# A change to a kernel

A Trainium2 kernel in Tile. Each change is traced through the code before it is run; then its result is given, and at the end why.

## The inputs

From the reference program:

~~~python
D_MODEL = 1024
BATCH = 1
SEQ = 4096
DEPTH = 1
DEC_BATCH = 1
DEC_SEQ = 64
PAST_LEN = 1024
CHUNK = 64
D_MIX = 2 * D_MODEL
D_A = D_MIX // 2
GMLP_HEADS = 8
GMLP_HEAD_DIM = D_A // GMLP_HEADS
GMLP_CHUNK = 128
D_B = D_MIX - D_A
SSM_HEAD_DIM = 64
SSM_HEADS = D_B // SSM_HEAD_DIM
SSM_GROUPS = 2
SSM_STATE = 128
GN = SSM_GROUPS * SSM_STATE
CONV_W = 4
CONV_DIM = D_B + 2 * GN
SSD_CHUNK = CHUNK
D_IN_PROJ = 3 * D_A + D_B + CONV_DIM + SSM_HEADS
SPLITS = (D_A, 2 * D_A, 3 * D_A, 3 * D_A + D_B, 3 * D_A + D_B + CONV_DIM)
EPS = 1e-5
kernel_name = "hybrid_gmlp_ssd_streaming_step"
_first_inputs = setup_inputs
_narrow_inputs = setup_inputs
~~~

The reference program's inputs, by name, type and shape:

~~~text
x_prompt: float32 [1, 4096, 1024]
x_sample: float32 [1, 64, 1024]
state_ssm: float32 [1, 1, 16, 64, 128]
state_conv: float32 [1, 1, 3, 1536]
norm_in_w: float32 [1, 1024]
w_in: float32 [1, 1024, 5648]
gmlp_ln_w: float32 [1, 1024]
gmlp_ln_b: float32 [1, 1024]
gmlp_ws: float32 [1, 8, 128, 128]
gmlp_bs: float32 [1, 8, 128]
conv_w: float32 [1, 4, 1536]
conv_b: float32 [1, 1536]
dt_bias: float32 [1, 16]
a_log: float32 [1, 16]
d_skip: float32 [1, 16]
ssm_norm_w: float32 [1, 1024]
w_out: float32 [1, 2048, 1024]
norm_f_w: float32 [1024]
~~~

## The kernel

This version passes the check below. Parts that the changes do not touch are left out, as marked.

~~~python
from contextlib import ExitStack
import concourse.bass as bass
import concourse.tile as tile
from concourse import mybir
from concourse.masks import make_identity
from concourse._compat import with_exitstack
F32 = mybir.dt.float32
F32R = mybir.dt.float32r
AF = mybir.ActivationFunctionType
ALU = mybir.AluOpType
PSUM = bass.MemoryType.PSUM
DRAM = bass.MemoryType.DRAM
P = 128
EPS = 1e-5
ADD, SUB = ALU.add, ALU.subtract
# ... lines 16 to 19 left out
HEADS = 16
HD = 64
GROUPS = 2
NST = 128
CONV = DB + 2 * GROUPS * NST
CT = CONV // P
# ... lines 26 to 28 left out
SB = 6
# ... lines 30 to 37 left out
def bc(ap, axis, shape):
    return ap.unsqueeze(axis).to_broadcast(shape)
# ... lines 40 to 68 left out
):
# ... lines 70 to 82 left out
    keep = ctx.enter_context(tc.tile_pool(name="keep", bufs=1))
    dram = ctx.enter_context(tc.tile_pool(name="dram", bufs=1, space=DRAM))
    ab, where = [], {}
    for bi, chunks in enumerate(blocks):
        n = chunks[-1][0] + chunks[-1][1]
        ab.append(dram.tile([2 * D, n], F32, tag=f"ab{bi}", name=f"ab{bi}"))
        for off, L, gc, smp in chunks:
            where[gc] = (bi, off)
    ident = keep.tile([P, P], F32, tag="ident", name="ident")
    make_identity(nc, ident)
# ... lines 93 to 97 left out
    NPR = 8 + 8 + 4 * CT + CT + 8 + 8
    prm = keep.tile([P, NPR], F32, tag="prm", name="prm")
    LNW, LNB, CW, CB, SNW, DSK = 0, 8, 16, 16 + 4 * CT, 16 + 5 * CT, 24 + 5 * CT
    def rsqrt_mean(out, ss, scale):
        dve.tensor_scalar(out, ss, scale, EPS, ALU.mult, ALU.add)
        pool.tensor_tensor(out, out, mhalf[: out.shape[0]].to_broadcast(list(out.shape)), ALU.pow)
    late = []
    def phase1(p2):
# ... lines 106 to 119 left out
        wk = right(est, "wk", 2)
# ... lines 121 to 134 left out
        dtb = cst.tile([P, HEADS], F32, tag="dtb", name="dtb")
        ab_ = cst.tile([P, HEADS], F32, tag="ab_", name="ab_")
# ... lines 137 to 149 left out
        def save_conv(nm, dst, tag="x"):
            row = wk.tile([P, P], F32, tag=tag, name="crow", padded_shape=[P, D], bufs=4)
            t = wk.tile([P, 3, CT], F32, tag="cvo", name="cvo", bufs=1)
            dve.tensor_copy(t, carry[nm].rearrange("p c k -> p k c"))
            pt = psf()
            pe.transpose(pt[: 3 * CT, :P], t.rearrange("p k c -> p (k c)"), ident)
# ... lines 156 to 158 left out
        def save_state(dst):
            t = wk.tile([P, 8, P], F32, tag="x", name="sto", bufs=4)
            for q in range(2):
                pt = ps4()
                for i in range(4):
                    j = 4 * q + i
                    pe.transpose(
                        pt[:, i, :], S[:, j // 4, 2 * (j % 4) : 2 * (j % 4) + 2, :].rearrange("p h d -> p (h d)"), ident
# ... lines 167 to 171 left out
        def fetch_state(src):
            t = wk.tile([P, 8, P], F32, tag="x", name="sti", bufs=4)
            sp.dma_start(t, src[0, 0].rearrange("h p n -> (h p) n").rearrange("(j q) n -> q j n", q=P))
            return t
        def set_state(t):
            for q in range(2):
                pt = ps4()
                for i in range(4):
                    pe.transpose(pt[:, i, :], t[:, 4 * q + i, :], ident)
# ... lines 181 to 206 left out
        class Operands:
# ... lines 208 to 220 left out
            def fetch(self, n=99):
                while self.cols and n:
# ... lines 223 to 232 left out
                    if u[0] == "v":
                        if spare:
                            t = wk.tile([P, 4 * WGD], F32, tag="acb", name="wa12")
# ... lines 236 to 251 left out
                    if spare:
                        raw[n1] = wk.tile([P, h], F32, tag="ea", name="wa11")
                        raw[n2] = wk.tile([P, h], F32, tag="xdt", name="wa12")
# ... lines 255 to 339 left out
        def halves(chunks):
            return [(off, L, gc, smp) for off, L, gc, smp in chunks]
        def xrows(chunks, kh, T, tag="acb"):
# ... lines 343 to 346 left out
            def load(ci):
                off, L, gc, smp = chunks[ci]
                t = wk.tile([P, D], F32, tag=tag, name="xt", padded_shape=[P, 4 * WGD])
# ... lines 350 to 354 left out
            def norm(ci):
                off, L, gc, smp = chunks[ci]
                t = held[ci]
                if kh == 0:
                    sq = wk.tile([P, D], mybir.dt.bfloat16, tag="xh", name="sqj", bufs=1)
                    ss = wk.tile([P, 1], F32, tag="ss1", name="ss1", bufs=4)
                    act.activation(sq[:L], t[:L], AF.Square, accum_out=ss[:L])
                    rsqrt_mean(rsx[:L, ci : ci + 1], ss[:L], 1.0 / D)
                dve.tensor_scalar(t[:L, : D // 2], t[:L, : D // 2], rsx[:L, ci : ci + 1], None, ALU.mult)
            def turn(ci):
                off, L, gc, smp = chunks[ci]
                t = held.pop(ci)
                pt = ps4()
                for i in range(4):
                    pe.transpose(pt[:, i, :L], t[:L, i * P : (i + 1) * P], ident[:L, :L])
                for i in range(4):
                    k = 4 * kh + i
                    act.activation(xq[:, k, off : off + L], pt[:, i, :L], AF.Copy, scale=nwt[:, k : k + 1])
# ... lines 373 to 381 left out
        def right_operands(start=False):
# ... lines 383 to 385 left out
            sl = [slice(2 * i, 2 * i + 2) for i in range(2)]
# ... lines 387 to 415 left out
        def last_operands():
            T = sum(c[1] for c in blocks[-1])
# ... lines 418 to 424 left out
            return [lambda i=i: split(slice(2 * i, 2 * i + 2)) for i in range(4)]
# ... lines 426 to 458 left out
        def rows0_norm(ci):
            t = rows0[ci]
            sq = wk.tile([P, D], mybir.dt.bfloat16, tag="xh", name="sqj", bufs=1)
            ss = wk.tile([P, 1], F32, tag="ss1", name="ss1", bufs=4)
            act.activation(sq, t, AF.Square, accum_out=ss)
            rsqrt_mean(rsx[:, ci : ci + 1], ss, 1.0 / D)
            dve.tensor_scalar(t, t, rsx[:, ci : ci + 1], None, ALU.mult)
        def rows0_turn(ci, kh):
            t, xq = rows0[ci], xq_view(TS)
            pt = ps4()
            for i in range(4):
                k = 4 * kh + i
                pe.transpose(pt[:, i, :], t[:, k * P : (k + 1) * P], ident)
            for i in range(4):
                k = 4 * kh + i
                o = xq[:, k, ci * P : (ci + 1) * P]
                if kh:
                    dve.tensor_scalar(o, pt[:, i, :], nwt[:, k : k + 1], None, ALU.mult)
                else:
                    act.activation(o, pt[:, i, :], AF.Copy, scale=nwt[:, k : k + 1])
# ... lines 479 to 495 left out
            sp.dma_start(ab_, a_log[0].partition_broadcast(P))
            sp.dma_start(
                crow[: 3 * CT, :], state_conv[0, 0].rearrange("k c -> (k c)").rearrange("(r q) -> r q", q=P)
            )
            for hq in range(2):
                sp.dma_start(wsl[hq], gmlp_ws[0, 4 * hq : 4 * hq + 4].rearrange("h t s -> t h s"))
                sp.dma_start(
                    bsb[hq], gmlp_bs[0, 4 * hq : 4 * hq + 4].rearrange("h t -> (h t)").partition_broadcast(P)
                )
        def vectors():
            dve.tensor_copy(drow, bc(dsm, 2, [8, 2, HD]))
            pt = psf()
            pe.transpose(pt[:, :DSK], prow[:DSK, :], ident[:DSK, :DSK])
            pe.transpose(pt[:, DSK:NPR], drow.rearrange("j t q -> j (t q)"), ident[:8, :8])
            dve.tensor_copy(prm, pt[:, :NPR])
            act.activation(ab_, ab_, AF.Exp)
            dve.tensor_scalar(ab_, ab_, -1.0, None, ALU.mult)
            pt = psf()
            pe.transpose(pt[:, : 3 * CT], crow[: 3 * CT, :], ident[: 3 * CT, : 3 * CT])
            dve.tensor_copy(
                carry["s"].rearrange("p c k -> p k c"), pt[:, : 3 * CT].rearrange("p (k c) -> p k c", k=3)
            )
        def mixing_weights(hq):
            dve.memset(wsl[hq][0:64, :, 64:P], 0.0)
            pt = ps4()
            for i in range(4):
                pe.transpose(pt[:, i, :], wsl[hq][:, i, :], ident)
            dve.tensor_copy(wst[:, 4 * hq : 4 * hq + 4, :], pt)
        def mixing_bias(hq):
            pt = ps4()
            pe.matmul(pt, ones, wst[:, 4 * hq : 4 * hq + 4, :], start=True, stop=True)
            for i in range(4):
                h = 4 * hq + i
                dve.scalar_tensor_tensor(
                    bT[:, h, :], pt[:, i, :], prm[:, LNB + h : LNB + h + 1], bsb[hq][:, i * P : (i + 1) * P],
                    ALU.mult, ALU.add,
                )
        for ci in range(3):
            rows0_load(ci)
        ops.fetch(1)
        for ci in range(3, SB):
            rows0_load(ci)
        ops.fetch()
        parameters()
        dve.memset(carry["p"], 0.0)
        dve.memset(S, 0.0)
        ro = right_operands(True)
        for ci in range(3):
            rows0_norm(ci)
        ops.ahead(1)
        for ci in range(3):
            rows0_turn(ci, 0)
        run(ro[1])
        for ci in range(3):
            rows0_turn(ci, 1)
        ops.ahead()
        run(ro[2])
        turns0 = [[lambda ci=ci, kh=kh: rows0_turn(ci, kh) for kh in range(2)] for ci in range(SB)]
        hooks = {
            0: ([lambda ci=ci: rows0_norm(ci) for ci in (3, 4, 5)] + turns0[3], turns0[4]),
            1: (turns0[5] + ro["T1"] + ro["T2"] + ro["T4"] + ro[4], []),
            2: (ro[6] + ro["T3"], []),
            3: (ro[7], []),
            4: (ro[5], []),
            5: (ro[3], []),
        }
        pend = []
        class Block:
            def __init__(self, bi):
                self.bi, self.chunks = bi, blocks[bi]
                self.C = len(self.chunks)
                self.T = self.chunks[-1][0] + self.chunks[-1][1]
                self.full = [c for c in self.chunks if c[1] == P]
# ... lines 569 to 575 stand in the diff
                off, L, gc, smp = self.chunks[ci]
                mv = wk.tile([P, 2], F32, tag="mv", name="mv")
                dve.bn_aggr(mv[:L], self.bst[:L, ci].rearrange("p a b -> p (a b)"))
                rs = wk.tile([P, 1], F32, tag="rs1", name="rs1", bufs=4)
                rsqrt_mean(rs[:L], mv[:L, 1:2], 1.0)
                dve.tensor_scalar(rows, rows, mv[:L, 0:1], rs[:L, 0:1], ALU.subtract, ALU.mult)
            def mix(self, h):
                full = len(self.full)
                cgroups = [list(range(i, min(i + 4, full))) for i in range(0, full, 4)]
                if full < self.C:
                    cgroups.append([self.C - 1])
                V = self.V(h)
                for cg in cgroups:
                    L = self.chunks[cg[0]][1]
                    n = len(cg)
                    pt = ps4()
                    for i, ci in enumerate(cg):
                        pe.matmul(pt[:, i, :L], V[:L, ci, :], wst[:L, h, :L], start=True, stop=True)
                    dve.scalar_tensor_tensor(
                        V[:, cg[0] : cg[0] + n, :L],
                        pt[:, :n, :L],
                        prm[:, LNW + h : LNW + h + 1],
                        bc(bT[:, h, :L], 1, [P, n, L]),
                        ALU.mult,
                        ALU.add,
                    )
            def decay(self):
                C, dtr, chunks = self.C, self.dtr, self.chunks
                CH = C * HEADS
                f = lambda t: t[:, :C].rearrange("p c h -> p (c h)")
                t0, t1, t2 = (
                    wk.tile([P, SB, HEADS], F32, tag=("cbm", "bth", "btl")[i], name=f"sp{i}", bufs=1)
                    for i in range(3)
                )
                x_, a_, b_, c_ = f(dtr), f(t0), f(t1), f(t2)
                def one():
                    dve.scalar_tensor_tensor(a_, x_, -1.0, x_, ALU.mult, ALU.min)
                    act.activation(a_, a_, AF.Exp)
                def two():
                    dve.tensor_scalar(b_, a_, 2.0, None, ALU.add)
                    dve.reciprocal(b_, b_)
                    dve.tensor_tensor(a_, a_, b_, ALU.mult)
                    dve.tensor_tensor(b_, a_, a_, ALU.mult)
                    dve.tensor_scalar(c_, b_, 1.0 / 15, 1.0 / 13, ALU.mult, ALU.add)
                def three():
                    for m in (11, 9, 7, 5, 3, 1):
                        dve.tensor_tensor(c_, c_, b_, ALU.mult)
                        dve.tensor_scalar(c_, c_, 1.0 / m, None, ALU.add)
                def four():
                    dve.tensor_tensor(c_, c_, a_, ALU.mult)
                    dve.tensor_scalar(c_, c_, 2.0, None, ALU.mult)
                    dve.scalar_tensor_tensor(x_, x_, 0.0, c_, ALU.max, ALU.add)
                    dve.tensor_tensor(t0[:, :C], dtr[:, :C], bc(ab_, 1, [P, C, HEADS]), ALU.mult)
                    if chunks[-1][3] and chunks[-1][1] < P:
                        dve.memset(t0[chunks[-1][1] :, C - 1, :], 0.0)
# ... lines 631 to 640 stand in the diff
                return [one, two, three, four, cumsum, spread]
            def ssd_fetch(self, ci, gi):
                acb = wk.tile([P, 8, P], F32, tag="acb", name="acb")
                r0 = ci * HEADS + 8 * gi
                sp.dma_start(
                    acb.rearrange("p h t -> p (h t)"),
                    self.acd[r0 : r0 + 8, :].rearrange("h t -> (h t)").partition_broadcast(P),
                )
                self.sh[ci, gi] = {"acb": acb}
            def ssd_shared(self, ci):
                off, L, gc, smp = self.chunks[ci]
                cs = slice(off, off + L)
                xb = self.xb
                pcb = ps4()
                for gi in range(GROUPS):
                    pe.matmul(pcb[:L, gi, :L], xb(8 + gi)[:, cs], xb(10 + gi)[:, cs], start=True, stop=True)
                    pe.transpose(pcb[:L, 2 + gi, :], xb(8 + gi)[:, cs], ident)
                self.sh[ci] = {"pcb": pcb}
            def ssd_shared2(self, ci):
                off, L, gc, smp = self.chunks[ci]
                s = self.sh[ci]
                pcb = s.pop("pcb")
                cbm = wk.tile([P, GROUPS, P], F32, tag="cbm", name="cbm", bufs=1)
                dve.tensor_tensor(cbm[:L, :, :L], pcb[:L, 0:2, :L], bc(triu[:L, :L], 1, [L, 2, L]), ALU.mult)
                bth = wk.tile([P, GROUPS, P], F32R, tag="bth", name="bth", bufs=1)
                btl = wk.tile([P, GROUPS, P], F32R, tag="btl", name="btl", bufs=1)
                act.copy(bth[:L], pcb[:L, 2:4, :])
                dve.tensor_tensor(btl[:L], pcb[:L, 2:4, :], bth[:L].bitcast(F32), ALU.subtract)
                s["cbm"], s["bt"] = cbm, (bth, btl)
            def ssd_decay(self, ci, gi):
# ... lines 671 to 680 stand in the diff
                    act.activation(
# ... lines 682 to 698 stand in the diff
                dve.tensor_tensor(M[:L, :, :L], M[:L, :, :L], bc(cbm[:L, gi, :L], 1, [L, 8, L]), ALU.mult)
            def ssd_x(self, ci, gi):
                off, L, gc, smp = self.chunks[ci]
                cs = slice(off, off + L)
                px = ps4()
                for i in range(4):
                    pe.transpose(px[:L, i, :], self.xb(4 * gi + i)[:, cs], ident)
# ... lines 706 to 711 stand in the diff
                xdt = wk.tile([P, 8, HD], F32, tag="xdt", name="xdt")
                dve.tensor_tensor(
                    xdt[:L],
                    px[:L].rearrange("p a (b c) -> p (a b) c", b=2),
                    bc(self.dtr[:L, ci, h0 : h0 + 8], 2, [L, 8, HD]),
# ... lines 717 to 722 stand in the diff
                s = self.sh[ci, gi]
                M, xdt = s["acb"], s["xdt"]
                py = ps4()
                for i in range(8):
                    e = i % 2
                    pe.matmul(py[64 * e : 64 * e + 64, i // 2, :L], xdt[:L, i, :], M[:L, i, :L], start=True, stop=True)
                po = ps4()
                for j in range(4):
                    pe.matmul(
                        po[:, j, :L],
                        S[:, gi, 2 * j : 2 * j + 2, :].rearrange("p h d -> p (h d)"),
                        self.xb(10 + gi)[:, cs],
                        start=True,
                        stop=True,
                    )
                s["py"], s["po"] = py, po
            def ssd_xd(self, ci, gi):
                off, L, gc, smp = self.chunks[ci]
                s = self.sh[ci, gi]
                xdt, dte = s["xdt"], s["dte"]
                dve.tensor_tensor(xdt[:L], xdt[:L], bc(dte[:L, 0, :], 2, [L, 8, HD]), ALU.mult)
                xh = wk.tile([P, 8, HD], F32R, tag="xh", name="xh", bufs=1)
                act.copy(xh[:L], xdt[:L])
                s["xh"] = xh
            def ssd_y2(self, ci, gi):
                off, L, gc, smp = self.chunks[ci]
                s = self.sh[ci, gi]
                ea = s["ea"]
                dve.tensor_tensor(ea[:, :, :L], s.pop("po")[:, :, :L], ea[:, :, :L], ALU.mult)
                dve.tensor_tensor(ea[:, :, :L], s.pop("py")[:, :, :L], ea[:, :, :L], ALU.add)
            def ssd_xl(self, ci, gi):
                off, L, gc, smp = self.chunks[ci]
                s = self.sh[ci, gi]
# ... lines 756 to 769 stand in the diff
                bth, btl = self.sh[ci]["bt"]
                pst = pss.tile([P, 8, HD], F32, tag="ss", name="pst")
                pe.matmul(pst, bth[:L, gi, :], s["xh"][:L], start=True, stop=False)
                pe.matmul(pst, bth[:L, gi, :], s["xl"][:L], start=False, stop=False)
                pe.matmul(pst, btl[:L, gi, :], s["xh"][:L], start=False, stop=True)
                s["pst"] = pst
            def ssd_state2(self, ci, gi):
                s = self.sh.pop((ci, gi))
                dve.tensor_tensor(S[:, gi], S[:, gi], bc(s["dte"][:, 1, :], 2, [P, 8, HD]), ALU.mult)
                dve.tensor_tensor(S[:, gi], S[:, gi], s["pst"], ALU.add)
            def ssd_steps(self, before=None, after=None):
                us = [(ci, gi) for ci in range(self.C) for gi in range(GROUPS)]
                out = []
                add = lambda f, *a: out.append(lambda: f(*a))
                add(self.ssd_fetch, *us[0])
                add(self.ssd_shared, 0)
                add(self.ssd_fetch, *us[1])
                add(self.ssd_decay, *us[0])
                add(self.ssd_m, *us[0])
                add(self.ssd_x, *us[0])
                add(self.ssd_shared2, 0)
                add(self.ssd_xdt, *us[0])
                add(self.ssd_m2, *us[0])
                for i, u in enumerate(us):
                    nx = us[i + 1] if i + 1 < len(us) else None
                    if before:
                        out += before(*u)
                    add(self.ssd_y, *u)
                    if nx:
                        add(self.ssd_decay, *nx)
                    add(self.ssd_xd, *u)
                    if nx:
                        add(self.ssd_m, *nx)
                    add(self.ssd_xl, *u)
                    add(self.ssd_y2, *u)
# ... lines 805 to 812 stand in the diff
                        add(self.ssd_xdt, *nx)
                    add(self.ssd_state2, *u)
                    if nx:
                        if nx[1] == 0:
                            add(self.ssd_shared2, nx[0])
                        add(self.ssd_m2, *nx)
                        if i + 2 < len(us):
                            add(self.ssd_fetch, *us[i + 2])
                    if after:
                        out += after(*u)
                return out
            def sumsq(self, ssum):
                chunks, full = self.chunks, self.full
                def f(pt):
                    for ci, (off, L, gc, smp) in enumerate(chunks):
                        pe.matmul(pt[:L, ci : ci + 1], ssum[:, off : off + L], ones[:, 0:1], start=True, stop=True)
                    n, g0 = len(full), full[0][2]
                    rsqrt_mean(rsb[:, g0 : g0 + n], pt[:, :n], 1.0 / DB)
                    for ci in range(n, len(chunks)):
                        off, L, gc, smp = chunks[ci]
                        rsqrt_mean(rsb[:L, gc : gc + 1], pt[:L, ci : ci + 1], 1.0 / DB)
                return f
        class Strassen(Block):
            def __init__(self, bi):
                super().__init__(bi)
                self.BC = arena[:, : 4 * TS].rearrange("p (c t) -> p c t", c=4)
                self.X = arena[:, 4 * TS : CT * TS].rearrange("p (c t) -> p c t", c=8)
# ... lines 840 to 845 stand in the diff
                self.alloc(SB)
                V = self.Vt
                for vg in range(2):
                    gl, gr = 2 * vg, 2 * vg + 1
                    for iq, q in enumerate(ORDER):
                        hi, lo = ops.get(self.bi, ("v", vg), q)
                        thi, tlo = hop[q][:, 0], hop[q][:, 1]
                        pvs = []
                        for i in range(HC):
                            pv = pm()[:, :WGD]
                            for j in range(4):
                                a, b = thi[:, j, i * P : (i + 1) * P], tlo[:, j, i * P : (i + 1) * P]
                                pe.matmul(pv, a, hi[:, j, :], start=(j == 0), stop=False)
                                pe.matmul(pv, a, lo[:, j, :], start=False, stop=False)
                                pe.matmul(pv, b, hi[:, j, :], start=False, stop=(j == 3))
                            pvs.append(pv)
                        before, after = hooks.pop(7 * vg + iq, ([], [])) if self.bi == 0 else ([], [])
                        run(before)
                        ops.ahead()
                        fill.tick()
                        for i, pv in enumerate(pvs):
                            c11, c12 = V[:, i, gl], V[:, HC + i, gl]
                            c21, c22 = V[:, i, gr], V[:, HC + i, gr]
                            stat = lambda c, g: dve.bn_stats(self.bst[:, c, g, :], V[:, c, g, :WG])
                            self.add_up(q, pv, (c11, c12, c21, c22))
                            if q == 2:
                                stat(i, gl)
                            elif q == 7:
                                stat(i, gr)
                            elif q == 5:
                                stat(HC + i, gr)
                            elif q == 3:
                                stat(HC + i, gl)
                        run(after)
                        while pend and q == 7 and vg == 0:
                            pend.pop()(psf())
                dve.tensor_tensor(
                    self.dtr.rearrange("p c (g n) -> p c g n", g=4),
                    V[:, :, :, WG:],
                    bc(dtb.rearrange("p (g n) -> p g n", g=4), 1, [P, SB, 4, 4]),
                    ADD,
                )
            def products(self, u, place, hold=None):
                cs = [place(i, j) for i in (1, 2) for j in (1, 2)]
                for q in ORDER:
                    hi, lo = ops.get(self.bi, u, q)
                    thi, tlo = hop[q][:, 0], hop[q][:, 1]
                    b = pm()[:, :N2]
                    for j in range(4):
                        pe.matmul(b, hi[:, j, :], thi[:, j, :], start=j == 0, stop=False)
                        pe.matmul(b, hi[:, j, :], tlo[:, j, :], start=False, stop=False)
                        pe.matmul(b, lo[:, j, :], thi[:, j, :], start=False, stop=j == 3)
                    ops.ahead()
                    yield q
                    if len(cs[0].shape) == 3:
                        b = b.rearrange("p (c t) -> p c t", c=HC)
                    self.add_up(q, b, cs, hold)
            def add_up(self, q, b, cs, hold=None):
                c11, c12, c21, c22 = cs
                if q == 1:
                    act.copy(c12, b)
                elif q == 2:
                    dve.tensor_tensor(c11, b, c12, ADD)
                elif q == 4:
                    if hold is None:
                        act.copy(c21, b)
                    else:
                        hold.append(b)
                elif q == 6:
                    dve.tensor_tensor(c12, b, c12, ADD)
                elif q == 7:
                    dve.tensor_tensor(c22, b, c12, ADD)
# ... lines 918 to 926 left out
            def conv(self, i):
# ... lines 928 to 933 left out
                half = lambda j: slice(3 + (j - 1) * N2, 3 + j * N2)
                self.unit(("c", i), lambda a, j: raws[a - 1][:, half(j)])
                out = []
                for c, raw in zip(pair, raws):
                    o = self.xb(c)
                    cw = lambda k, c=c: prm[:, CW + k * CT + c : CW + k * CT + c + 1]
                    def one(o=o, raw=raw, cw=cw, c=c):
                        act.activation(
                            o, raw[:, 3 : 3 + TS], AF.Identity, bias=prm[:, CB + c : CB + c + 1], scale=cw(3)
                        )
                        dve.scalar_tensor_tensor(o, raw[:, 2 : 2 + TS], cw(2), o, ALU.mult, ALU.add)
                    def two(o=o, raw=raw, cw=cw):
                        dve.scalar_tensor_tensor(o, raw[:, 1 : 1 + TS], cw(1), o, ALU.mult, ALU.add)
                    def three(o=o, raw=raw, cw=cw, c=c):
                        dve.scalar_tensor_tensor(o, raw[:, 0:TS], cw(0), o, ALU.mult, ALU.add)
# ... lines 949 to 952 left out
            def u_unit(self, i):
                ts = [ring.tile([P, TS + 6], F32, tag="at", name="ut") for _ in range(2)]
                half = lambda j: slice((j - 1) * N2, j * N2)
                self.unit(("u", i), lambda a, j: ts[a - 1][:, half(j)])
                def mul(a):
                    t3 = ts[a][:, :TS].rearrange("p (c t) -> p c t", c=SB)
                    dve.tensor_tensor(self.V(2 * i + a), t3, self.V(2 * i + a), ALU.mult)
                return [lambda: mul(1), lambda: mul(0)]
            def g_unit(self, i):
                ts = [ring.tile([P, TS + 6], F32, tag="at", name="at") for _ in range(2)]
                half = lambda j: slice((j - 1) * N2, j * N2)
                self.unit(("g", i), lambda a, j: ts[a - 1][:, half(j)])
                out = []
                for a in range(2):
                    h = 2 * i + a
                    def gate(t=ts[a], h=h):
                        t3 = t[:, :TS].rearrange("p (c t) -> p c t", c=SB)
                        dve.tensor_tensor(t3, self.V(h), t3, ALU.mult)
# ... lines 971 to 978 left out
            def z_fin(self, t, acc):
                def one():
                    x3 = self.xb(t).rearrange("p (c t) -> p c t", c=SB)
                    dve.tensor_tensor(x3, x3, self.V(t), ALU.mult)
                    sp.dma_start(ab[self.bi][D + t * P : D + (t + 1) * P, :], self.xb(t))
# ... lines 984 to 991 left out
            def run(self):
                bi = self.bi
                if bi == 0:
                    fill.over(14)
                    fill.later += [lambda: None] * 7 + [vectors]
                    fill.later += [lambda f=f, hq=hq: f(hq) for f in (mixing_weights, mixing_bias) for hq in range(2)]
                self.v_stage()
                fill.flush()
                for ci in range(SB):
                    fill.later.append(
                        lambda ci=ci: self.layer_norm(ci, self.Vt[:, ci, :, :WG])
                    )
                dec = self.decay()
                fill.later += dec[:2]
                fill.later += [lambda h=h: self.mix(h) for h in range(4)] + dec[2:4]
                fill.later += [lambda: self.mix(4), lambda: self.mix(5), dec[4], lambda: self.mix(6), dec[5], lambda: self.mix(7)]
                fill.over(38)
                for i in range(6):
                    fill.urgent(self.conv(i), 5)
                fill.tick()
                while fill.later:
                    fill.later.pop(0)()
                fill.later += self.ssd_steps()
                fill.over(8 * 7 - 2)
                for i in range(4):
                    fill.urgent(self.u_unit(i), 4)
                    fill.urgent(self.g_unit(i), 6)
                fill.flush()
                nxt = blocks[bi + 1]
                final = bi + 1 == last_b
                T2 = sum(c[1] for c in nxt)
                fill.later += xrows(nxt, 0, T2)
                ro = right_operands() if not final else None
                if not final:
                    fill.later += ro["T1"]
                accs = []
                def acc():
                    if not accs:
                        accs.append(ring.tile([P, TS + 6], F32, tag="at", name="ssum"))
                    return accs[0]
                fill.over(13)
                self.unit(("z", 0), self.z_place(0))
                fill.urgent(self.z_silu(0) + self.z_fin(0, acc) + self.z_fin(1, acc), 6)
                self.unit(("z", 1), self.z_place(1))
                fill.flush()
                fill.later += self.z_silu(1) + self.z_fin(2, acc) + self.z_fin(3, acc)
                rows = xrows(nxt, 1, T2)
                if final:
                    fill.later += rows + last_operands()
                else:
                    fill.later += rows[:4] + ro[1] + rows[4:]
                    for nm in (2, "T2", "T4", 4, 6, "T3", 7, 5, 3):
                        fill.later += ro[nm]
                fill.over(15)
                duo = [self.products(("z", i), self.z_place(i)) for i in (2, 3)]
                for _ in range(8):
                    for g in duo:
                        if next(g, None) is not None:
                            fill.tick()
                fill.flush()
                tail = []
                for i in (2, 3):
                    tail += self.z_silu(i)
                for t in range(4, 8):
                    tail += self.z_fin(t, acc)
                run(tail)
                pend.append(self.sumsq(acc()))
        for bi in range(last_b):
            Strassen(bi).run()
        est.close()
        big = right(st, "big_last")
        wk = right(sst, "wk_last", 2)
        p2.open_a()
# ... lines 1065 to 1070 stand in the diff
                bi, chunks, C, T, full = self.bi, self.chunks, self.C, self.T, self.full
                TP = P * len(full)
                hhi, hlo = hops_last["h"]
                segs = [(0, 0, TP, "p"), (TP + 3, TP, T - TP, "s")]
                self.Vt = big.tile([P, GH, C, P], F32, tag="V", name="V")
                self.XB = big.tile([P, CT, T], F32, tag="XB", name="XB")
                ssum = p2.wr.tile([P, T], F32, tag="ssum", name="ssum")
                wdt = big.tile([P, KT, HEADS], F32, tag="wdt", name="wdt")
                sp.dma_start(wdt, w_in[0, :, DT0 : DT0 + HEADS].rearrange("(k p) c -> p k c", p=P))
                V = self.Vt
                Vf = V.rearrange("p h c t -> p h (c t)")
                self.alloc(C)
                dve.memset(self.dtr, 0.0)
                nw_done = [0]
                def wsplit(raw_ap, hi_ap, lo_ap):
                    act.copy(hi_ap, raw_ap)
                    eng = pool if nw_done[0] % 2 else dve
                    eng.tensor_tensor(lo_ap, raw_ap, hi_ap.bitcast(F32), ALU.subtract)
                def wtriple():
                    n = 4 * WGD
                    return (
                        wp.tile([P, n], F32, tag="wx", name="raw", bufs=3),
                        big.tile([P, n], F32R, tag="whi", name="whi", bufs=3),
                        big.tile([P, n], F32R, tag="wlo", name="wlo", bufs=3),
                    )
                def wtile(col):
                    raw, hi, lo = (t[:, : KT * P].rearrange("p (k c) -> p k c", k=KT) for t in wtriple())
                    sp.dma_start(raw, w_in[0, :, col : col + P].rearrange("(k p) c -> p k c", p=P))
                    wsplit(raw, hi, lo)
                    nw_done[0] += 1
                    return hi, lo
                def vtile(q, kh):
                    raw, hi, lo = (t.rearrange("p (k c) -> p k c", k=4) for t in wtriple())
                    r0 = kh * 4 * P
                    sp.dma_start(
                        raw[:, :, :WG],
                        w_in[0, r0 : r0 + 4 * P, V0 + q * WG : V0 + (q + 1) * WG].rearrange("(k p) c -> p k c", p=P),
                    )
                    wsplit(raw[:, :, :WG], hi[:, :, :WG], lo[:, :, :WG])
                    wsplit(wdt[:, 4 * kh : 4 * kh + 4, 4 * q : 4 * q + 4], hi[:, :, WG:], lo[:, :, WG:])
                    return hi, lo
                order = list(range(8, CT)) + list(range(8))
                wreqs = [(vtile, q, kh) for q in range(4) for kh in range(2)]
                wreqs += [(wtile, X0 + c * P) for c in order]
                for h in range(GH):
                    wreqs += [(wtile, U0 + h * P), (wtile, G0 + h * P)]
                wreqs += [(wtile, Z0 + t * P) for t in range(8)]
                wready = []
                def prefetch(n):
                    while len(wready) < n and wreqs:
                        r = wreqs.pop(0)
                        wready.append((r, r[0](*r[1:])))
                def getw(*req):
                    prefetch(1)
                    r, w = wready.pop(0)
                    assert r == req, (r, req)
                    return w
                prefetch(3)
                for q in range(4):
                    vw = [getw(vtile, q, 0), getw(vtile, q, 1)]
                    prefetch(1)
                    pvs = [pm() for _ in range(C)]
                    for kh in range(2):
                        for ci in range(C):
                            off, L, gc, smp = chunks[ci]
                            pv = pvs[ci]
                            hi, lo = vw[kh]
                            for kk in range(4):
                                k = 4 * kh + kk
                                a, b = hhi[:, k, off : off + L], hlo[:, k, off : off + L]
                                pe.matmul(pv[:L, :WGD], a, hi[:, kk, :], start=(k == 0), stop=False)
                                pe.matmul(pv[:L, :WGD], a, lo[:, kk, :], start=False, stop=False)
                                pe.matmul(pv[:L, :WGD], b, hi[:, kk, :], start=False, stop=(k == KT - 1))
# ... lines 1144 to 1152 left out
                for ci, (off, L, gc, smp) in enumerate(chunks):
                    self.layer_norm(ci, V[:L, :, ci, :])
                    if smp:
                        vo = wk.tile([P, GH, P], F32, tag="x", name="vo", bufs=4)
                        lw = wk.tile([P, GH, P], F32, tag="x", name="lw", bufs=4)
                        sp.dma_start(lw[:L].rearrange("p h t -> p (h t)"), gmlp_ln_w[0].partition_broadcast(L))
                        dve.tensor_tensor(vo[:L], V[:L, :, ci, :], lw[:L], ALU.mult)
                        lb = wk.tile([P, GH, P], F32, tag="x", name="lb", bufs=4)
# ... lines 1161 to 1171 left out
                def conv(i):
# ... lines 1173 to 1175 left out
                    raw = wk.tile([P, T + 6], F32, tag="cvr", name="cvr")
# ... lines 1177 to 1181 left out
                    for so, t0_, n, nm in segs:
                        o = self.XB[:, c, t0_ : t0_ + n]
                        cw = lambda k: prm[:, CW + k * CT + c : CW + k * CT + c + 1]
                        dve.tensor_scalar(
                            o, raw[:, so + 3 : so + 3 + n], cw(3), prm[:, CB + c : CB + c + 1], ALU.mult, ALU.add
                        )
                        for k in (2, 1, 0):
                            dve.scalar_tensor_tensor(o, raw[:, so + k : so + k + n], cw(k), o, ALU.mult, ALU.add)
                        dve.tensor_copy(carry[nm][:, c, :], raw[:, so + n : so + n + 3])
                    act.activation(self.XB[:, c, :T], self.XB[:, c, :T], AF.Silu)
                def uproj(h):
# ... lines 1193 to 1195 left out
                    dve.tensor_tensor(Vf[:, h, :T], pp, Vf[:, h, :T], ALU.mult)
                def gproj(h):
# ... lines 1198 to 1202 left out
                    dve.tensor_tensor(at[:, :T], Vf[:, h, :T], at[:, :T], ALU.mult)
# ... lines 1204 to 1209 left out
                def zfin(t):
                    dve.tensor_tensor(Vf[:, t, :T], self.XB[:, t, :T], Vf[:, t, :T], ALU.mult)
# ... lines 1212 to 1227 left out
                def before(ci, gi):
                    if not chunks[ci][3] or gi:
                        return []
                    return [lambda: save_state(ssm_prompt), lambda: set_state(self.sh["state"])]
                def after(ci, gi):
# ... lines 1233 to 1235 left out
                    if (ci, gi) == (C - 2, 0):
                        out.append(lambda: self.sh.update(state=fetch_state(state_ssm)))
# ... lines 1238 to 1272 left out
    class Phase2:
        KH = KT // 2
        N = D // 2
# ... lines 1276 to 1287 left out
        def open_c(self):
            self.wb.append(self.pool("wb1"))
            self.wk = self.pool("wk2")
# ... lines 1291 to 1303 left out
        def prep_w(self, br, j, r):
            lc, rc = slice(0, self.N), slice(self.N, D)
            for kh in range(2):
                if br:
                    i = SNW + kh * self.KH + j
                    act.activation(r[kh], r[kh], AF.Copy, scale=prm[:, i : i + 1])
# ... lines 1310 to 1331 left out
        def load(self, br, gc):
            L = P if gc < NCH else LS
            bi, off = where[gc]
            t = self.raw_tile().rearrange("p (k t) -> p k t", k=KT)[:, :, :L]
            sp.dma_start(t, ab[bi].rearrange("(k p) t -> p k t", p=P)[:, br * KT : (br + 1) * KT, off : off + L])
# ... lines 1337 to 1349 left out
        def rows(self, br, gc):
            L = P if gc < NCH else LS
            t = self.wk.tile([P, D], F32, tag="x", name="xt", bufs=4)
# ... lines 1353 to 1371 left out
        def accum(self, br, gc, t, c, src, L=P):
            if br:
                dve.scalar_tensor_tensor(t[:L, c], src, rsb[:L, gc : gc + 1], t[:L, c], ALU.mult, ADD)
            else:
                dve.tensor_tensor(t[:L, c], src, t[:L, c], ADD)
        def finish(self, br, gc, t):
# ... lines 1378 to 1381 left out
            ss = self.wk.tile([P, 2], F32, tag="ss2", name="ss2", bufs=4)
            sq = self.wk.tile([P, D], mybir.dt.bfloat16, tag="sq2", name="sq2")
            act.activation(sq[:L], t[:L], AF.Square, accum_out=ss[:L, 0:1])
            rsqrt_mean(ss[:L, 1:2], ss[:L, 0:1], 1.0 / D)
            dve.scalar_tensor_tensor(t[:L], t[:L], ss[:L, 1:2], self.nfb[:L], ALU.mult, ALU.mult)
            sp.dma_start(y_prompt[0, gc * P : (gc + 1) * P, :] if gc < NCH else y_sample[0], t[:L])
        def tmp(self, tag, bufs=1):
            return self.wk.tile([P, self.N], F32, tag=tag, name=tag, bufs=bufs)
        def pair(self, br, gc, A, t0, t1, steps=None):
            lc, rc = slice(0, self.N), slice(self.N, D)
# ... lines 1392 to 1417 left out
        def single(self, br, gc):
            lc, rc = slice(0, self.N), slice(self.N, D)
# ... lines 1420 to 1435 left out
        def main(self):
# ... lines 1437 to 1441 left out
            self.nfb = self.wk.tile([P, D], F32, tag="nfb", name="nfb")
# ... lines 1443 to 1526 left out
~~~

## The check

Each version is built for the chip and then run in the instruction-level simulator with its race detector on. The run must end, and the outputs must be finite and agree with the reference within bounds. A version can fail by a data race, a semaphore race, a deadlock, NaN or inf, wrong values, a read of memory that it has not written, or a refusal by the build. The simulator fills memory that was never written with NaN and refuses most reads of bytes that still belong to an earlier tile. Tile gives a tile its slot at its first write; tiles of one tag take their slots in the order in which the code first writes them, while other ready work may be reordered; a deadlock over slots is found when the kernel is built.

## Change 1, to the kernel above

~~~diff
--- before.py
+++ after.py
@@ -569,7 +569,7 @@
                 self.sh = {}
             def alloc(self, maxc):
                 self.dtr = wk.tile([P, maxc, HEADS], F32, tag="dtr", name="dtr")
-                self.acu = wk.tile([P, maxc, HEADS], F32, tag="acu", name="acu")
+                self.nac = wk.tile([P, maxc, HEADS], F32, tag="acu", name="nac")
                 self.bst = wk.tile([P, maxc, 4, 6], F32, tag="bst", name="bst")
                 self.acd = dram.tile([maxc * HEADS, P], F32, tag=f"acd{self.bi}", name=f"acd{self.bi}")
             def layer_norm(self, ci, rows):
@@ -631,10 +631,10 @@
                 def cumsum():
                     pt = psf()
                     pe.matmul(pt[:, :CH], triu, f(t0), start=True, stop=True)
-                    dve.tensor_copy(f(self.acu), pt[:, :CH])
+                    dve.tensor_scalar(f(self.nac), pt[:, :CH], -1.0, None, ALU.mult)
                 def spread():
                     pt = psf()
-                    pe.transpose(pt[:CH, :P], f(self.acu), ident)
+                    pe.transpose(pt[:CH, :P], f(self.nac), ident)
                     acT = wk.tile([P, P], F32, tag="xl", name="acT", bufs=1)
                     dve.tensor_copy(acT[:CH], pt[:CH, :P])
                     sp.dma_start(self.acd[:CH], acT[:CH])
@@ -671,10 +671,10 @@
                 off, L, gc, smp = self.chunks[ci]
                 h0 = 8 * gi
                 s = self.sh[ci, gi]
-                acb, acu = s["acb"], self.acu
+                acb, nac = s["acb"], self.nac
                 dte = wk.tile([P, 2, 8], F32, tag="dte", name="dte")
-                dve.tensor_tensor(dte[:, 0, :], acb[:, :, L - 1], acu[:, ci, h0 : h0 + 8], ALU.subtract)
-                dve.tensor_copy(dte[:, 1, :], acb[:, :, L - 1])
+                dve.tensor_tensor(dte[:, 0, :], nac[:, ci, h0 : h0 + 8], acb[:, :, L - 1], ALU.subtract)
+                dve.tensor_scalar(dte[:, 1, :], acb[:, :, L - 1], -1.0, None, ALU.mult)
                 act.activation(dte, dte, AF.Exp)
                 ea = wk.tile([P, 4, P], F32, tag="ea", name="ea")
                 for e in range(2):
@@ -682,17 +682,16 @@
                         ea[64 * e : 64 * e + 64, :, :L],
                         acb[64 * e : 64 * e + 64, :, :L].rearrange("p (j e) t -> p j e t", e=2)[:, :, e, :],
                         AF.Exp,
+                        scale=-1.0,
                     )
                 s["dte"], s["ea"] = dte, ea
             def ssd_m(self, ci, gi):
                 off, L, gc, smp = self.chunks[ci]
                 h0 = 8 * gi
-                M = self.sh[ci, gi]["acb"]
+                M, nac = self.sh[ci, gi]["acb"], self.nac[:L, ci, h0 : h0 + 8]
+                dve.tensor_tensor(M[:L, :, :L], M[:L, :, :L], bc(nac, 2, [L, 8, L]), ALU.max)
                 for i in range(8):
-                    dve.tensor_scalar(
-                        M[:L, i, :L], M[:L, i, :L], self.acu[:L, ci, h0 + i : h0 + i + 1], 0.0, ALU.subtract, ALU.min
-                    )
-                act.activation(M[:L, :, :L], M[:L, :, :L], AF.Exp)
+                    act.activation(M[:L, i, :L], M[:L, i, :L], AF.Exp, bias=nac[:, i : i + 1], scale=-1.0)
             def ssd_m2(self, ci, gi):
                 off, L, gc, smp = self.chunks[ci]
                 M, cbm = self.sh[ci, gi]["acb"], self.sh[ci]["cbm"]
@@ -706,6 +705,7 @@
                 self.sh[ci, gi]["px"] = px
             def ssd_xdt(self, ci, gi):
                 off, L, gc, smp = self.chunks[ci]
+                cs = slice(off, off + L)
                 h0 = 8 * gi
                 s = self.sh[ci, gi]
                 px = s.pop("px")
@@ -717,6 +717,10 @@
                     ALU.mult,
                 )
                 s["xdt"] = xdt
+                for j in range(4):
+                    o = self.xb(4 * gi + j)[:, cs]
+                    dcol = DSK + 4 * gi + j
+                    act.activation(o, o, AF.Copy, scale=prm[:, dcol : dcol + 1])
             def ssd_y(self, ci, gi):
                 off, L, gc, smp = self.chunks[ci]
                 cs = slice(off, off + L)
@@ -756,14 +760,10 @@
                 xl = wk.tile([P, 8, HD], F32R, tag="xl", name="xl", bufs=1)
                 dve.tensor_tensor(xl[:L], s["xdt"][:L], s["xh"][:L].bitcast(F32), ALU.subtract)
                 s["xl"] = xl
-            def ssd_y3(self, ci, gi, js):
+            def ssd_y3(self, ci, gi):
                 off, L, gc, smp = self.chunks[ci]
-                cs = slice(off, off + L)
-                ea = self.sh[ci, gi]["ea"]
-                for j in js:
-                    o = self.xb(4 * gi + j)[:, cs]
-                    dcol = DSK + 4 * gi + j
-                    dve.scalar_tensor_tensor(o, o, prm[:, dcol : dcol + 1], ea[:, j, :L], ALU.mult, ALU.add)
+                x4 = self.x4(gi)[:, :, off : off + L]
+                dve.tensor_tensor(x4, x4, self.sh[ci, gi]["ea"][:, :, :L], ALU.add)
             def ssd_state(self, ci, gi):
                 off, L, gc, smp = self.chunks[ci]
                 s = self.sh[ci, gi]
@@ -805,8 +805,7 @@
                     if nx:
                         add(self.ssd_x, *nx)
                     add(self.ssd_state, *u)
-                    add(self.ssd_y3, *u, (0, 1))
-                    add(self.ssd_y3, *u, (2, 3))
+                    add(self.ssd_y3, *u)
                     if nx:
                         if nx[1] == 0:
                             add(self.ssd_shared, nx[0])
@@ -840,6 +839,8 @@
                 self.Vt = arena[:, CT * TS :].rearrange("p (c g n) -> p c g n", c=SB, g=4)
             def xb(self, c):
                 return self.X[:, c] if c < 8 else self.BC[:, c - 8]
+            def x4(self, gi):
+                return self.X[:, 4 * gi : 4 * gi + 4]
             def V(self, h):
                 return head(self.Vt, h)
             def v_stage(self):
@@ -1065,6 +1066,8 @@
         class Last(Block):
             def xb(self, c):
                 return self.XB[:, c]
+            def x4(self, gi):
+                return self.XB[:, 4 * gi : 4 * gi + 4]
             def V(self, h):
                 return self.Vt[:, h]
             def run(self):
~~~

### Trace

1. Hunks in order.
 - `alloc`: `self.acu` becomes `self.nac`, same tag "acu", same shape [P, maxc, 16].
 - `cumsum`: the PSUM copy becomes a multiply by -1. `spread`: transposes `nac`, so DRAM `acd` holds the negated sums.
 - `ssd_decay`: `dte` rows 0 and 1 are rewritten, and the `ea` exponential gets `scale=-1.0`.
 - `ssd_m`: eight subtract/min instructions and one Exp become one broadcast max and eight Exp with a [L,1] bias.
 - `ssd_xdt`: four new ScalarE in-place scalings of `xb(4*gi+j)[:, cs]` by `prm[:, dcol]`.
 - `ssd_y3`: four `scalar_tensor_tensor` become one add over `x4(gi)`, and `js` is dropped.
 - `ssd_steps`: two y3 steps become one.
 - `x4` is added to `Strassen` and `Last`.

2. Names. Is every `self.acu` reader renamed? The printed readers were `cumsum`, `spread`, `ssd_decay` and `ssd_m`; all four now use `nac`. Both classes obtain the tile from `alloc`: `self.alloc(SB)` and `self.alloc(C)`. The tag stays "acu" with equal bytes, so pool space and slot rotation are unchanged. Some lines of `Last.run` are left out; nothing printed there names `acu` or `ssd_y3`.

3. Sign through `cumsum` and `spread`. Let A be the running sum of dt·a, which is non-increasing because `ab_` is -exp(..) and dt is non-negative. Then `nac[s,c,h] = -A_s`. The source is `pt[:, :CH]` in PSUM and the output is fp32 SBUF on VectorE, which may read PSUM with one tensor input. For SB=6, CH=96, and the transpose puts `pt[:96,:128]` into `acT` and `acd[:96]`. `ssd_fetch` with r0 = 16·ci + 8·gi reads rows 0..7 for (0,0) and 88..95 for (5,1), so `acb[p,h,t] = -A_t`. All bytes read are written.

4. `ssd_decay`. Row 0 is `nac - acb[..., L-1]` = -A_s + A_last, the old value. Row 1 is -1·(-A_last) = A_last, also the old value. Shapes: `nac[:, ci, h0:h0+8]` is [P,8] and `acb[:, :, L-1]` is [P,8] with stride 128. Both SBUF inputs start at partition 0, which avoids the different-quadrant case the Trainium skill warns of for VectorE. `ea` is exp(-1·(-A_t)) = exp(A_t), at most 1. In the short chunk (L=64), `acb[..., 63]` is A at its last real row. Rows 64 and above have zero in t0 by `dve.memset(t0[chunks[-1][1] :, C - 1, :], 0.0)`, so `nac` there is the last sum and the exponent is about zero. No overflow.

5. `ssd_m`, by value. Old: exp(min(A_t - A_s, 0)). New: M = max(-A_t, -A_s) = -min(A_t, A_s), then exp(-M - A_s) = exp(min(A_t, A_s) - A_s). The two agree. For t=s=0, M equals `nac` and the exponent is 0. For t=127, s=0, M=-A_127 and the exponent is A_127 - A_0. For t=0, s=127, M=-A_127 and the exponent is 0, masked later by `cbm` with `triu`. Could a value with t < s become inf before the mask, giving inf·0? M is never below `nac` on that row, so the exponent cannot be positive. The Trainium skill gives ACTIVATE as func(scale·in + bias), one fused multiply-add, which matches the formula's sign.

6. `ssd_m`, by operand. `nac` here is `self.nac[:L, ci, h0:h0+8]`, [L,8]; `bc(nac, 2, [L,8,L])` repeats each head along t. The Exp for head i takes `bias=nac[:, i : i + 1]`, [L,1], with matching partitions 0..L-1 and a legal per-partition fp32 bias. Does the max destroy `acb` before `ssd_decay` has read it? Steps run `ssd_decay(*nx)`, then `ssd_xd(*u)`, then `ssd_m(*nx)`. The reads precede the write in program order and Tile orders the WAR between engines. The max and the eight Exps are a VectorE-to-ScalarE RAW on the same tile, which Tile tracks too. Then `ssd_m2` multiplies on VectorE after all eight.

7. New scaling in `ssd_xdt`. Does anything still need unscaled X? Its printed SSD reader is `ssd_x`, `pe.transpose(px[:L, i, :], self.xb(4 * gi + i)[:, cs], ident)`. In the prologue `ssd_x(*us[0])` comes before `ssd_xdt(*us[0])`; in the loop `ssd_x(*nx)` comes before `ssd_xdt(*nx)`. `xdt` itself takes `px`, the PSUM copy of unscaled x. The ScalarE write after TensorE's read is a tracked WAR. `ssd_y` reads `xb(10 + gi)` and `ssd_shared` reads `xb(8 + gi)` and `xb(10 + gi)`; the scaled indices are 0..3 and 4..7 only, so B and C stay intact.

8. Count of scalings. us for C=6 has 12 units. Unit 0 is scaled in the prologue, units 1 to 11 once each through `nx`, and at i=11 `nx` is None. Each unit covers its own four tiles and its own `off:off+L`: (0,0) tiles 0..3 columns 0..127, (0,1) tiles 4..7 same columns, (5,1) tiles 4..7 columns 640..767. No region is scaled twice or missed. The next chunk is untouched since `cs` is cut by columns. `dcol = DSK + 4*gi + j` is the old index, `DSK`..`DSK+7`, within NPR. Conv boundary columns come from raws rather than X: the printed `Last` conv has `raw[:, so + n : so + n + 3]`.

9. `ssd_y3`. Old: x·D + ea. New: (x·D) already in place, plus `ea[:, :, :L]`. It runs after `ssd_y2(*u)`, which completes `ea`, and before `ssd_state2` pops `self.sh[ci, gi]`. Shapes: `x4(gi)[:, :, off:off+L]` is [P,4,L] and ea is [P,4,L]. In `Strassen`, `self.X[:, 4*gi+j]` is `xb(4*gi+j)` as `c < 8`; in `Last`, `XB[:, 4*gi+j]` is the same tile. Exact in-place aliasing of a two-source op has no shifted overlap. For unit u, ScalarE's scaling precedes VectorE's add by program order with a tracked RAW. The later `z_fin` multiply comes after `fill.flush()` in `Strassen`.

10. Slots and steps. No tile or PSUM tile is added, so slot order per tag is unchanged. The added ScalarE instructions wait only for earlier transposes and for parameters set up in `vectors`, so no cycle forms. One fewer step per unit alters the pacing of `fill` in `Strassen`; `fill.flush()` follows the unit loop there, and nothing printed indexes a step by number. Reading the same engine's output (max in place after the VectorE copies) is left to the semaphores Tile emits.

11. Weighing. No fault was found. The riskiest new access is the in-place scaling of X, closed by `add(self.ssd_x, *nx)` preceding `add(self.ssd_xdt, *nx)` and by `px` carrying the unscaled values. Next is the sign algebra in `ssd_m`, closed by the max keeping the exponent non-positive. The remaining doubt is an unprinted reader in `Last`. The forecast is that the version passes.

Verdict before the run: it passes the check (chance of passing: 93 in 100).

### Result

The version passed the check. It also gave the right result on a Trainium2 chip.

## Why change 1 passed

A near version produced NaN or inf:

~~~text
NonfiniteError: dt.float32@acb_2258_set+256:[[1024, 128], [1, 128]]_acted has 1156 nonfinite elements, 7.0556640625%
~~~

From that version to this one:

~~~diff
--- before.py
+++ after.py
@@ -637,5 +637,5 @@
                     pe.transpose(pt[:CH, :P], f(self.nac), ident)
                     acT = wk.tile([P, P], F32, tag="xl", name="acT", bufs=1)
-                    dve.tensor_scalar(acT[:CH], pt[:CH, :P], -1.0, None, ALU.mult)
+                    dve.tensor_copy(acT[:CH], pt[:CH, :P])
                     sp.dma_start(self.acd[:CH], acT[:CH])
                 return [one, two, three, four, cumsum, spread]
@@ -674,6 +674,6 @@
                 acb, nac = s["acb"], self.nac
                 dte = wk.tile([P, 2, 8], F32, tag="dte", name="dte")
-                dve.tensor_tensor(dte[:, 0, :], acb[:, :, L - 1], nac[:, ci, h0 : h0 + 8], ALU.add)
-                dve.tensor_copy(dte[:, 1, :], acb[:, :, L - 1])
+                dve.tensor_tensor(dte[:, 0, :], nac[:, ci, h0 : h0 + 8], acb[:, :, L - 1], ALU.subtract)
+                dve.tensor_scalar(dte[:, 1, :], acb[:, :, L - 1], -1.0, None, ALU.mult)
                 act.activation(dte, dte, AF.Exp)
                 ea = wk.tile([P, 4, P], F32, tag="ea", name="ea")
@@ -683,4 +683,5 @@
                         acb[64 * e : 64 * e + 64, :, :L].rearrange("p (j e) t -> p j e t", e=2)[:, :, e, :],
                         AF.Exp,
+                        scale=-1.0,
                     )
                 s["dte"], s["ea"] = dte, ea
@@ -688,15 +689,12 @@
                 off, L, gc, smp = self.chunks[ci]
                 h0 = 8 * gi
-                M = self.sh[ci, gi]["acb"]
+                M, nac = self.sh[ci, gi]["acb"], self.nac[:L, ci, h0 : h0 + 8]
+                dve.tensor_tensor(M[:L, :, :L], M[:L, :, :L], bc(nac, 2, [L, 8, L]), ALU.max)
                 for i in range(8):
-                    act.activation(
-                        M[:L, i, :L], M[:L, i, :L], AF.Exp, bias=self.nac[:L, ci, h0 + i : h0 + i + 1]
-                    )
+                    act.activation(M[:L, i, :L], M[:L, i, :L], AF.Exp, bias=nac[:, i : i + 1], scale=-1.0)
             def ssd_m2(self, ci, gi):
                 off, L, gc, smp = self.chunks[ci]
                 M, cbm = self.sh[ci, gi]["acb"], self.sh[ci]["cbm"]
-                dve.scalar_tensor_tensor(
-                    M[:L, :, :L], M[:L, :, :L], 1.0, bc(cbm[:L, gi, :L], 1, [L, 8, L]), ALU.min, ALU.mult
-                )
+                dve.tensor_tensor(M[:L, :, :L], M[:L, :, :L], bc(cbm[:L, gi, :L], 1, [L, 8, L]), ALU.mult)
             def ssd_x(self, ci, gi):
                 off, L, gc, smp = self.chunks[ci]
~~~

The easiest place to break was the exponential in `ssd_m`. Where t < s, A_t - A_s is positive and can be large, and the triangular `cbm` is multiplied in only afterwards. The rule comes from the code's algebra and from the message: the exponent must be bounded before Exp, because the check refuses a nonfinite intermediate.

In this version `acb` holds -A_t and `nac` holds -A_s. The `ALU.max` line makes M at least -A_s, so `bias=nac[:, i : i + 1], scale=-1.0` gives min(A_t, A_s) - A_s, never above zero.

The near version stored +A in `acT`, had no max, and ran Exp on A_t - A_s directly. It capped the result only later, with `ALU.min` against 1.0 in `ssd_m2`. Its message names an `acb` view of 128 by 128, the shape of one head's ScalarE output, with 1156 nonfinite elements. 1156 of 16384 is 7.0557 %, as printed. Where t >= s the exponent A_t - A_s is never above zero, so only entries with t < s can overflow. The later min would turn inf into 1, but the check had already stopped.

The max needs negated sums, hence the sign changes in `acT`, in both `dte` rows and in the `ea` scale. The kernel before change 1 clamped with `ALU.subtract, ALU.min` before its Exp.

The trace in hindsight. Step 5 decided it: it asked whether a value with t < s could become inf before the mask, and closed that with the max.

Step 10 is false twice. "wait only for earlier transposes and for parameters": the in-place scaling also reads X, so it also depends on the conv writes, and the seven added Exps wait for the max. "max in place after the VectorE copies": no VectorE copy writes M; the DMA in `ssd_fetch` does, and `ssd_decay` only reads it. Neither changes the outcome. Step 4 drops a sign: in the short chunk `acb[..., 63]` is -A at the last real row, and `nac` below it is the negated last sum; its zero exponent still holds.

Steps 2, 8 and 11 left room for unprinted lines in `Last`; the pass settles that doubt, as it does the scaling of X. The chip result is also reported right.

To carry over. When a clamp around an exponential is moved or rewritten, check that it still bounds the exponent before Exp for the entries a later mask removes; a min after Exp does not stop the intermediate inf.
